# A change to a kernel

A Trainium2 kernel in raw Bass for eight cores. Each change is traced through the code before it is run; then its result is given, and at the end why.

## The inputs

From the reference program:

~~~python
D_MODEL = 1024
BATCH = 4
SEQ = 4096
DEPTH = 1
GRID_W = 64
NA_HEADS = 8
NA_HEAD_DIM = 64
NA_WIDTH = NA_HEADS * NA_HEAD_DIM
NA_WIN_ROWS = 8
NA_WIN_COLS = 16
F_GROUPS = 4
F_GROUP_DIM = 128
F_WIDTH = F_GROUPS * F_GROUP_DIM
MEM_TOKENS = 256
MEM_HEADS = 4
MEM_HEAD_DIM = 128
MEM_WIDTH = MEM_HEADS * MEM_HEAD_DIM
N_BRANCHES = 3
D_FF = 4 * D_MODEL
IN_WIDTH = 3 * NA_WIDTH + F_WIDTH + MEM_WIDTH + N_BRANCHES * D_MODEL
EPS = 1e-6
NEG_INF = -1e30
def setup_inputs(seed: int = 0) -> dict:
    key = jax.random.key(seed)
    ks = jax.random.split(key, 20)
    f32 = jnp.float32
    def w(k, shape, fan_in):
        return jax.random.normal(k, shape, f32) * (fan_in ** -0.5)
    def gain(k, n):
        return 1.0 + 0.02 * jax.random.normal(k, (n,), f32)
    return {
        "x": jax.random.normal(ks[0], (BATCH, SEQ, D_MODEL), f32),
        "mem": jax.random.normal(ks[1], (BATCH, MEM_TOKENS, D_MODEL), f32),
        "norm1_g": gain(ks[2], D_MODEL),
        "w_in": w(ks[3], (D_MODEL, IN_WIDTH), D_MODEL),
        "b_gate": 0.01 * jax.random.normal(ks[4], (N_BRANCHES * D_MODEL,), f32),
        "na_q_g": gain(ks[5], NA_HEAD_DIM),
        "na_k_g": gain(ks[6], NA_HEAD_DIM),
        "na_rpb": 0.1 * jax.random.normal(ks[7], (NA_HEADS, 2 * NA_WIN_ROWS - 1, 2 * NA_WIN_COLS - 1), f32),
        "w_na_o": w(ks[8], (NA_WIDTH, D_MODEL), NA_WIDTH),
        "w_f": w(ks[9], (F_WIDTH, D_MODEL), F_WIDTH),
        "mem_norm_g": gain(ks[10], D_MODEL),
        "w_mem_kv": w(ks[11], (D_MODEL, 2 * MEM_WIDTH), D_MODEL),
        "mem_q_g": gain(ks[12], MEM_HEAD_DIM),
        "mem_k_g": gain(ks[13], MEM_HEAD_DIM),
        "w_mem_o": w(ks[14], (MEM_WIDTH, D_MODEL), MEM_WIDTH),
        "w_out": w(ks[15], (D_MODEL, D_MODEL), D_MODEL),
        "norm2_g": gain(ks[16], D_MODEL),
        "w_ff1": w(ks[17], (D_MODEL, D_FF), D_MODEL),
        "w_ff2": w(ks[18], (D_FF, D_MODEL), D_FF),
    }
~~~

## The kernel

This version passes the check below. Parts that the changes do not touch are left out, as marked.

~~~python
from contextlib import ExitStack
import numpy as np
import ml_dtypes
import concourse.bass as bass
import concourse.mybir as mybir
from concourse.bass_utils import run_bass_kernel_spmd
F32 = mybir.dt.float32
BF16 = mybir.dt.bfloat16
AF = mybir.ActivationFunctionType
ALU = mybir.AluOpType
EPS = 1e-6
NEG = -1e30
D = 1024
SEQ = 4096
NOWN = 2048
NFR = 18
NE, NI = 16, 12
OCT = (((0, 24), (8, 16)), ((32, 56), (40, 48)))
def stored_tokens():
    pos = np.arange(4096)
    j, i = pos // 32, pos % 32
    side = np.where(j < 64, j // 8 % 2, j // 4 % 2)
    row = np.where(j < 64, j // 16 * 8 + j % 8, j // 8 * 4 + j % 4)
    return row, np.array(OCT)[side, i // 16, i % 2] + i % 16 // 2
def pair_column(i, side):
    return OCT[side][i // 16][i % 2] + i % 16 // 2
def column_place(col):
    for side in range(2):
        for half in range(2):
            for par in range(2):
                q = col - OCT[side][half][par]
                if 0 <= q < 8:
                    return side, 16 * half + 2 * q + par
def key_tiles(tl):
    if tl < 4:
        first = 0 if tl < 2 else 12
        return [first + c for c in ((3, 0, 1), (1, 2, 3))[tl % 2]] + ([16, 17] if tl >= 2 else [])
    rb, s = (tl - 4) // 4, tl % 4
    return [4 * b + c for b in (rb, rb + 1) for c in ((s - 1) % 4, s)]
def first_chunk(tl):
    return (0, 3, 6, 11)[tl] if tl < 4 else (0, 4, 8, 4)[tl % 4]
def tile_parts(tl):
    if tl < 4:
        return [(0 if tl < 2 else 7, 2 * (tl % 2) + n) for n in range(2)]
    rb, s = (tl - 4) // 4, tl % 4
    return [(2 * rb + 1, s), (2 * rb + 2, s)]
V_G1, V_G2, V_GM, V_BG, V_QG, V_KG, V_MQG, V_MKG = 0, 8, 16, 24, 48, 49, 50, 51
NVEC = 64
NBLK = 17
MEM_BLK = 5
def _mixed(*lists):
    return [it for its in zip(*lists) for it in its]
def _tb(kind, tb):
    return [(kind, tb, hp) for hp in range(4)]
def _vt(t0, n=4):
    return [("v", t, 0) for t in range(t0, t0 + n)]
_K1, _Q1, _K2, _Q2, _K3, _Q3 = _tb("k", 1), _tb("q", 1), _tb("k", 2), _tb("q", 2), _tb("k", 3), _tb("q", 3)
ITEMS = (_vt(0) + _tb("k", 0)[:3] + _vt(4, 1) + _tb("k", 0)[3:] + _vt(5, 1) + _tb("q", 0)[:2] + _vt(6, 1) + _tb("q", 0)[2:] + _vt(7, 1)
# ... lines 59 to 61 left out
NORMED = [i for i, it in enumerate(ITEMS) if it[0] in ("k", "q", "mk")]
UNIT = {i: u for u, i in enumerate(NORMED)}
NU1 = len(NORMED)
LAST_MEM = ITEMS.index(("mv", 1, 0))
LAST_Q = ITEMS.index(("q", 3, 3))
SLOTS = [("f", i) for i in range(30)] + [("q", 0), ("f", 30), ("q", 1), ("f", 31)]
SUMS_AFTER = {0: 1, 4: 2, 8: 3, 12: 4, 15: 5, 19: 6, 22: 7, 25: 8, 28: 9, 31: 10, 34: 11, 37: 12, 40: 13, 43: 14, 46: 15, 49: 16}
SQ_AFTER = {3: 2, 7: 3, 10: 4, **{i: n + 1 for i, n in SUMS_AFTER.items() if 4 <= n < NBLK - 1}}
CAST_AFTER = {1: 1, 7: 2}
WU_AFTER = (34, 41)
def h_block(n):
    return n if n < MEM_BLK else n - 1
def is_pair(it):
    return it[0] == "mk" or (it[0] == "k" and it[1] == 4)
BIAS_AT = len(ITEMS) - 4
def blocks_needed(it):
    kind, a, b = it
    if kind in ("mk", "mv"):
        return MEM_BLK + 1
    last = a // 2 if kind == "v" else min(2 * a + 1, 8)
    return (last if last < MEM_BLK else last + 1) + 1
SB = [0]
for _n in range(64):
    SB.append(SB[-1] + (len(key_tiles(_n % 16)) + 1) // 2)
SCORE_BANKS, OUT_BANKS = (0, 1, 2, 7), (3, 4)
def exp_groups(n):
    cnt, first = SB[n + 1] - SB[n], SB[n] % 4
    if first == 3:
        return [(0, 1), (1, cnt - 1)]
    return [(0, 2)] + [(2, 1)] * (cnt - 2)
H0, H1 = slice(0, 64), slice(64, 128)
HT_OFF = 0
R1_OFF = 32768
KT_OFF, VA_OFF, QT_OFF = R1_OFF, R1_OFF + 9216, R1_OFF + 18576
KM_OFF, VM_OFF = R1_OFF + 26768, R1_OFF + 27792
W0 = R1_OFF + 28816
ARENA = W0 + 43008
def build():
    nc = bass.Bass("TRN2", target_bir_lowering=False)
    def dram(n, s, d, kind="ExternalInput"):
        return nc.dram_tensor(n, s, d, kind=kind).ap()
# ... lines 103 to 121 left out
    def wview(w):
        return w.rearrange("(k p) c -> p k c", p=128)
    st = ExitStack()
    with st:
        def sb(n, s, d):
            return st.enter_context(nc.sbuf_tensor(n, s, d))
        def sem(n):
            return st.enter_context(nc.semaphore(n))
        ar = sb("arena", [128, ARENA], BF16)
        def reg(off, n):
            return ar[:, off:off + n]
        def regf(off, n):
            return ar[:, off:off + 2 * n].bitcast(F32)
# ... lines 135 to 139 left out
        psum = st.enter_context(nc.psum_tensor("psum", [128, 4096], F32))
        ps = [psum[:, 512 * i:512 * i + 512] for i in (0, 1, 2, 7, 4, 5, 6, 3)]
        psb = [p.bitcast(BF16) for p in ps]
        ident, blk64, ones, row_dft = cst[:, 0, :], cst[:, 1, :], cst[:, 2, :], cst[:, 3, :]
        HT = reg(HT_OFF, 32768).rearrange("p (k t) -> p k t", k=8)
        KT = reg(KT_OFF, 9216).rearrange("p (h t) -> p h t", h=4)
        Va = reg(VA_OFF, NFR * 520).rearrange("p (f h e) -> p f h e", f=NFR, h=8)
        QT = reg(QT_OFF, 8192).rearrange("p (h t) -> p h t", h=4)
# ... lines 148 to 161 left out
        Ur = [reg(W0 + 17664 + 512 * i, 512) for i in range(2)]
        Xr = [reg(W0 + 20480 + 512 * i, 512) for i in range(4)]
        wu = reg(W0 + 22528, 4096).rearrange("p (k c) -> p k c", k=8)
        wuf = regf(W0 + 26624, 2048).rearrange("p (k c) -> p k c", k=4)
# ... lines 166 to 170 left out
        XT = upper.rearrange("p k (j e) -> p k j e", j=4)
# ... lines 172 to 179 left out
        Z = reg(W0 + 16384, 8192).rearrange("p (m t) -> p m t", m=4)
# ... lines 181 to 195 left out
        w2s = [reg(o + 4096, 4096).rearrange("p (k c) -> p k c", k=4) for o in ffw]
        aTs = [upper[:, 4 * i:4 * i + 4, :] for i in range(2)]
        WORDER = ((2, 0), (1, 1), (0, 0))
        wst = [[regf(o + 4096 * h, 2048).rearrange("p (k c) -> p k c", k=8) for h in range(2)] for o in (W0 + 22528, QT_OFF)]
        def tile_of(tokens, f):
            return tokens[:, 256 * (f // 2) + f % 2:256 * (f // 2) + 256:2]
        def own_part(base, grp, s):
            o = base + 512 * (grp // 2) + 128 * (grp % 2)
            if s % 2:
                o += 128 * (s - 1)
                return oTf[:, o:o + 128].rearrange("p (r x) -> p r x", r=4)[:, :, 16:32]
            o, step = o + s // 2, 257 - s
            return oTf[:, o:o + 2 * step].rearrange("p (h z) -> p h z", h=2)[:, :, 0:128].rearrange("p h (r x) -> p h r x", r=4)[:, :, :, 0:16:2]
        def own_tile(base, tl):
            grp, c = tile_parts(tl)[0]
            o = base + 512 * (grp // 2) + 128 + 128 * (c - 1)
            return oTf[:, o:o + 768].rearrange("p (f z) -> p f z", f=2)[:, :, 0:128].rearrange("p f (r x) -> p f r x", r=4)[:, :, :, 16:32]
        def h_rows(k, r0, n):
            return HT[:, k, r0 * 64:(r0 + n) * 64]
        d_cst = sem("d_cst")
        d_x = [sem("d_x%d" % i) for i in range(3)]
        d_xa = [sem("d_xa%d" % i) for i in range(2)]
        d_wa, d_wb = [sem("d_wa%d" % i) for i in range(3)], [sem("d_wb%d" % i) for i in range(3)]
        v_cw, a_cw = sem("v_cw"), sem("a_cw")
        d_wkv, d_wu = sem("d_wkv"), sem("d_wu")
        a_warm = sem("a_warm")
        v_vec2, v_one = sem("v_vec2"), sem("v_one")
        a_sq, p_ss, a_ln, a_rs, v_h = sem("a_sq"), sem("p_ss"), sem("a_ln"), sem("a_rs"), sem("v_h")
        p_it, v_it = sem("p_it"), sem("v_it")
        f_sq, f_s, f_ln, f_ex = sem("f_sq"), sem("f_s"), sem("f_ln"), sem("f_ex")
        v_wu, g_qz, g_qc = sem("v_wu"), sem("g_qz"), sem("g_qc")
        d_nabe, a_nabe = sem("d_nabe"), sem("a_nabe")
        d_nabi, a_nabi = [sem("d_nabi%d" % i) for i in range(2)], sem("a_nabi")
        p_s, a_e, v_pm, p_o = sem("p_s"), sem("a_e"), sem("v_pm"), sem("p_o")
        v_r, v_on, p_ot, a_ot = sem("v_r"), sem("v_on"), sem("p_ot"), sem("a_ot")
        p_u, v_u, p_x, a_x = sem("p_u"), sem("v_u"), sem("p_x"), sem("a_x")
        d_xo = [sem("d_xo%d" % i) for i in range(4)]
        d_xt, d_tab, p_z, az, vz = sem("d_xt"), sem("d_tab"), sem("p_z"), sem("a_z"), sem("v_z")
        d_wmq, p_mq, v_mq = sem("d_wmq"), sem("p_mq"), sem("v_mq")
        m_cp, m_sq, m_s, m_ln, m_ex = sem("m_cp"), sem("m_sq"), sem("m_s"), sem("m_ln"), sem("m_ex")
        p_ms, a_me, p_mo, p_md = sem("p_ms"), sem("a_me"), sem("p_mo"), sem("p_md")
        a_ml, a_mx, v_mo = sem("a_ml"), sem("a_mx"), sem("v_mo")
        d_wf, d_cwf, p_wf, v_wf = sem("d_wf"), sem("d_cwf"), sem("p_wf"), sem("v_wf")
        d_wg, d_wout = [sem("d_wg%d" % i) for i in range(2)], sem("d_wout")
        p_g, p_y, a_g, v_m = sem("p_g"), sem("p_y"), sem("a_g"), sem("v_m")
        d_xr = [sem("d_xr%d" % i) for i in range(4)]
        p_x1, v_x1 = sem("p_x1"), sem("v_x1")
        n_sq, n_s, n_ln, n_rs, v_ht = sem("n_sq"), sem("n_s"), sem("n_ln"), sem("n_rs"), sem("v_ht")
        d_w1, d_w2 = [sem("d_w1_%d" % i) for i in range(2)], [sem("d_w2_%d" % i) for i in range(2)]
        p_f1, a_rl, a_at, p_f2, v_f2, d_y = sem("p_f1"), sem("a_rl"), sem("a_at"), sem("p_f2"), sem("v_f2"), sem("d_y")
        FOLD = {0: [(0, 0), (1, 1)], 1: [(2, 2), (3, 3)], 2: [(0, 4), (1, 5), (2, 6), (3, 7)], 3: [(1, 8), (2, 9), (3, 10)]}
        FOLD_FIRST, FOLD_AT = {16: (1,), 18: (5,), 19: (7,)}, {15: (0,), 16: (2,), 17: (3, 4), 18: (6,)}
        FOLD_BANK = (5, 5, 5, 6, 5, 6, 5, 6)
        ZUSE = [(0, 0, "a"), (1, 0, "v"), (2, 64, "v"), (2, 0, "v"), (3, 64, "a")]
        RING = (0, 1, 5, 6, 2, 3, 7, 4)
        def z_bank(q):
            return ps[RING[q % 8]]
        def query_bank(i):
            return ps[i - 2 if i in (2, 3) else 5]
        def score_bank(m, c):
            return ps[(2, 7)[c] if m == 0 else c]
        BR = (0, 2, 1)
        def gate_banks(idx):
            return ps[RING[(2 * idx + 4) % 8]], ps[RING[(2 * idx + 5) % 8]]
        def z_taken(e, q):
            b, i = q // 5, q % 5
            if ZUSE[i][2] == "a":
                e.wait_ge(az, 2 * b + (1 if i == 0 else 2))
            else:
                e.wait_ge(vz, 3 * b + i)
        def sync_prog(e):
            def load_w(n):
                wi, stage = WORDER[n]
                e.dma_start(out=wst[stage][0], in_=wqkv_d[wi, 0]).then_inc(d_wa[wi], 16)
                e.dma_start(out=wst[stage][1], in_=wqkv_d[wi, 1]).then_inc(d_wb[wi], 16)
            def load_halves(n):
                e.dma_start(out=xb[n][:, 0:1024], in_=xt_d[n][:, 0:1024]).then_inc(d_xa[n], 16)
                e.dma_start(out=xb[n][:, 1024:2048], in_=xt_d[n][:, 1024:2048]).then_inc(d_x[n], 16)
            def load_block(n):
                src = memt_d if n == MEM_BLK else xt_d[h_block(n)]
                e.dma_start(out=xb[n % 3], in_=src).then_inc(d_x[n % 3], 16)
            e.dma_start(out=cst[:], in_=cst_d).then_inc(d_cst, 16)
            e.dma_start(out=vec[:], in_=vecs_d).then_inc(d_cst, 16)
            load_halves(0)
            load_w(0)
            load_halves(1)
            load_w(1)
            load_block(2)
            e.wait_ge(v_cw, 1)
            e.wait_ge(a_cw, 1)
            load_w(2)
            for n in range(3, NBLK):
                e.wait_ge(v_h, 8 * (n - 2))
                load_block(n)
            for i in range(32):
                e.wait_ge(a_x, i + 1)
                for c2 in range(2):
                    e.dma_start(out=xsc_d[pair_column(i, c2)].rearrange("a j e -> (a j) e"), in_=Xr[i % 4][c2 * 64:(c2 + 1) * 64, :]).then_inc(d_xo[i % 4], 16)
            e.wait_ge(v_pm, 64)
            e.dma_start(out=ftab, in_=tab_d).then_inc(d_tab, 16)
            e.wait_ge(p_o, 64)
            e.dma_start(out=cwf, in_=cwf_d).then_inc(d_cwf, 16)
            for s in range(4):
                e.wait_ge(d_xo[s], 32 * 8)
            e.wait_ge(p_u, 32)
            for a in range(2):
                e.dma_start(out=upper[a * 64:(a + 1) * 64], in_=xsc_d[:, a].rearrange("c (k j) e -> c k (j e)", k=8)).then_inc(d_xt, 16)
            def load_x(tb):
                for h in range(2):
                    e.dma_start(out=x1[tb][:, :, h * 256:(h + 1) * 256], in_=xt_d[2 * tb + h].rearrange("p (k t) -> p k t", k=8)).then_inc(d_xr[tb], 16)
            e.wait_ge(v_mo, 16)
            load_x(0)
            e.wait_ge(p_y, 96)
            for tb in range(1, 4):
                load_x(tb)
            for i in range(32):
                tb, d = i // 8, i % 8
                if d % 2 == 1 and i < 30:
                    e.wait_ge(v_f2, 7 * 32 + i + 1)
                    e.dma_start(out=y[tb, :, d - 1:d + 1, :], in_=x1[tb][:, d - 1:d + 1, :]).then_inc(d_y, 16)
                elif i >= 30:
                    e.wait_ge(v_f2, 7 * 32 + i + 1)
                    e.dma_start(out=y[tb, :, d, :], in_=x1[tb][:, d, :]).then_inc(d_y, 16)
            e.wait_ge(d_y, 17 * 16)
        def gpsimd_prog(e):
            def square(i):
                if i == 0:
                    e.wait_ge(v_pm, 52)
                e.wait_ge(m_cp, i + 1)
                if i >= 2:
                    e.wait_ge(m_s, i - 1)
                e.tensor_tensor(out=msq[i % 2], in0=mtq[i % 3], in1=mtq[i % 3], op=ALU.mult).then_inc(m_sq, 1)
# ... lines 328 to 406 left out
        def wait_bank_read(e, g):
            grp, i = g // 48, g % 48
            if i < 16:
                e.wait_ge(a_rl, 16 * grp + i + 1)
            else:
                e.wait_ge(v_f2, 32 * grp + i - 16 + 1)
        def ff_bank(g):
            return ps[RING[(g + 6) % 8]]
        def out_bank(w):
            return ps[RING[(4 + w % 6) % 8]]
        def sums_bank(tb):
            return ps[RING[2 + tb % 2]]
        def merged_mul(idx):
            return (idx // 3) * 5 + (1, 2, 4)[idx % 3]
        def tensor_prog(e):
            def token_sums(n):
# ... lines 423 to 429 left out
                for k in range(8):
                    if n < 2 and k == 4:
                        e.wait_ge(a_sq, 2 * n + 2)
                    ins = e.matmul(out, lhsT=ones, rhs=sq[n % 2][:, k * 256:(k + 1) * 256], start=(k == 0), stop=(k == 7))
                ins.then_inc(p_ss, 1)
            def head_sums(i):
                u = UNIT[i]
                if u >= 2:
                    e.wait_ge(f_ln, u - 1)
                e.wait_ge(f_sq, u + 1)
                mat = ones if ITEMS[i][0] == "mk" else blk64
                e.matmul(ps[5 + u % 2][:], lhsT=mat, rhs=hsq[u % 2], start=True, stop=True).then_inc(f_s, 1)
            def wait_weights(kind, half):
                if kind == "q":
                    e.wait_ge(v_cw, 3 + half)
                else:
                    e.wait_ge((v_cw, a_cw)[half], "vk".index(kind) + 1)
            def project_half(i, half):
                wait_weights("v", half)
                cols = slice(256 * half, 256 * half + 256)
                for k in range(8):
                    if i == 0 and half == 0:
                        e.wait_ge(v_h, k + 1)
                    ins = e.matmul(ps[i][:, cols], lhsT=tile_of(HT[:, k, :], i), rhs=wqkv[2][:, k, cols], start=(k == 0), stop=(k == 7))
                if half == 1:
                    ins.then_inc(p_it, 1)
# ... lines 456 to 470 left out
                        for k in range(8):
                            if kind == "mk":
                                ins = e.matmul(half, lhsT=wkv[:, k, n * 128:(n + 1) * 128], rhs=hm[:, k, :], start=(k == 0), stop=(k == 7))
                            else:
                                ins = e.matmul(half, lhsT=wqkv[1][:, k, n * 128:(n + 1) * 128], rhs=h_rows(k, 32, 4), start=(k == 0), stop=(k == 7))
                    ins.then_inc(p_it, 1)
                    return
                for k in range(8):
                    if kind == "v":
                        ins = e.matmul(out, lhsT=tile_of(HT[:, k, :], a), rhs=wqkv[2][:, k, :], start=(k == 0), stop=(k == 7))
                    elif kind == "mv":
                        ins = e.matmul(out, lhsT=hm[:, k, a * 128:(a + 1) * 128], rhs=wkv[:, k, 512:1024], start=(k == 0), stop=(k == 7))
                    else:
                        w = wqkv["qkv".index(kind)][:, k, b * 128:(b + 1) * 128]
                        ins = e.matmul(out, lhsT=w, rhs=h_rows(k, 8 * a, 8), start=(k == 0), stop=(k == 7))
                ins.then_inc(p_it, 1)
            e.wait_ge(d_cst, 32)
            token_sums(0)
            project_half(0, 0)
            project_half(1, 0)
            for i in range(len(ITEMS)):
                if i < 2:
                    project_half(i, 1)
                else:
                    project(i)
                if i - 1 in UNIT:
                    head_sums(i - 1)
                if i in SUMS_AFTER:
                    token_sums(SUMS_AFTER[i])
            def slot_in(t, half):
                kind, i = SLOTS[t]
                out = ps[5 + t % 2][:]
                if half == 0 and t >= 2:
                    was, n = SLOTS[t - 2]
                    if was == "f":
                        e.wait_ge(a_x, n + 1)
                    else:
                        e.wait_ge(m_ln, n + 1)
                if kind == "q" and half == 0:
                    e.wait_ge(d_wmq, 16)
                for k in range(4 * half, 4 * half + 4):
                    if kind == "f":
                        ins = e.matmul(out, lhsT=HT[:, k, i:4096:32], rhs=wu[:, k, :], start=(k == 0), stop=(k == 7))
                    else:
                        ins = e.matmul(out, lhsT=wmq[:, k, 0:128], rhs=h_rows(k, 8 * i, 8), start=(k == 0), stop=(k == 7))
                if half == 1:
                    ins.then_inc(p_u if kind == "f" else p_mq, 1)
            def slot_out(t):
                kind, i = SLOTS[t]
                out = ps[5 + t % 2][:]
                if kind == "f":
                    e.wait_ge(v_u, i + 1)
                    e.matmul(out, lhsT=row_dft, rhs=Ur[i % 2], start=True, stop=True).then_inc(p_x, 1)
                else:
                    e.wait_ge(m_sq, i + 1)
                    e.matmul(out, lhsT=ones, rhs=msq[i % 2], start=True, stop=True).then_inc(m_s, 1)
            def scores(n):
                hp, tl = n // 16, n % 16
                tiles = key_tiles(tl)
                if tl == 0:
                    e.wait_ge(g_qc, 2 * hp + 2)
                for j, f in enumerate(tiles):
                    use = SB[n] + j // 2
                    if j % 2 == 0 and use >= 4:
                        e.wait_ge(a_e, use - 3)
                    ins = e.matmul(ps[SCORE_BANKS[use % 4]][:, (j % 2) * 256:(j % 2) * 256 + 256], lhsT=tile_of(KT[:, hp, :], f),
                                   rhs=qzz[hp % 2][:, tl].rearrange("p h q -> p (h q)"), start=True, stop=True)
                    if j % 2 == 1 or j == len(tiles) - 1:
                        ins.then_inc(p_s, 1)
            def outputs(n):
                hp, tl, par = n // 16, n % 16, n % 2
                tiles = key_tiles(tl)
                e.wait_ge(v_pm, n + 1)
                if n >= 2:
                    e.wait_ge(a_ot, n - 1)
                for hh in range(2):
                    for j, f in enumerate(tiles):
                        ins = e.matmul(ps[OUT_BANKS[par]][:, hh * 65:(hh + 1) * 65], lhsT=PTm[n % 3][:, j * 256 + hh * 128:j * 256 + (hh + 1) * 128],
                                       rhs=Va[:, f, 2 * hp + hh, :], start=(j == 0), stop=(j == len(tiles) - 1))
                ins.then_inc(p_o, 1)
            def turn_outputs(n):
                par = n % 2
                e.wait_ge(v_on, n + 1)
                e.transpose(out=psb[OUT_BANKS[par]][:, 512:640], in_=onb[par][:], identity=ident).then_inc(p_ot, 1)
            def query_projection(i):
                h, tb = i // 4, i % 4
                if i in (2, 3):
                    e.wait_ge(a_e, SB[63])
                elif i == 4:
                    e.wait_ge(m_ln, 2)
                else:
                    e.wait_ge(m_cp, i)
                for k in range(8):
                    ins = e.matmul(query_bank(i)[:], lhsT=wmq[:, k, h * 128:(h + 1) * 128], rhs=h_rows(k, 8 * tb, 8), start=(k == 0), stop=(k == 7))
                ins.then_inc(p_mq, 1)
# ... lines 566 to 586 left out
            for s in range(68):
# ... lines 588 to 593 left out
                if s in (64, 65):
                    query_projection(s - 62)
                if s % 2 == 0 and s // 2 < 34 and SLOTS[s // 2][0] == "f":
                    slot_out(s // 2)
                if 3 <= s < 67:
                    turn_outputs(s - 3)
                if s % 2 == 1 and s // 2 < 34 and SLOTS[s // 2][0] == "q":
                    slot_out(s // 2)
            def column_dft(q):
                b, (m, c0, _) = q // 5, ZUSE[q % 5]
                if q == 0:
                    e.wait_ge(d_tab, 16)
                    e.wait_ge(d_xt, 32)
                    e.wait_ge(a_me, 32)
                elif q == 2:
                    e.wait_ge(v_wf, 8)
                elif q == 4:
                    e.wait_ge(a_ml, 15)
                elif q == 5:
                    e.wait_ge(v_mo, 15)
                elif q == 6:
                    e.wait_ge(a_ml, 16)
                elif q == 7:
                    e.wait_ge(v_mo, 16)
                if q >= 8:
                    z_taken(e, q - 8)
                pos = z_bank(q)[:].rearrange("p (w j) -> p w j", j=16)
                for jj in range(8):
                    out = pos[:, :, jj:16 - jj:15 - 2 * jj].rearrange("p w h -> p h w")
                    ins = e.matmul(out, lhsT=XT[:, 2 * b + jj // 4, jj % 4, m * 128:(m + 1) * 128],
                                   rhs=ftab[:, 8 * b + jj, c0:c0 + 64].rearrange("p (h w) -> p h w", h=2), start=True, stop=True)
                ins.then_inc(p_z, 1)
            e.wait_ge(a_e, SB[64])
            for i in range(2, 20):
                if 3 <= i < 15:
                    query_projection(i + 1)
                for q in FOLD_FIRST.get(i, ()):
                    fold_wf(q)
                if 3 <= i < 17:
                    u = i - 1
                    if u == 2:
                        e.wait_ge(a_x, 32)
                    else:
                        e.wait_ge(m_ln, u)
                    e.wait_ge(m_sq, u + 1)
                    e.matmul(ps[6][:], lhsT=ones, rhs=msq[u % 2], start=True, stop=True).then_inc(m_s, 1)
                if i == 19:
                    column_dft(0)
                    column_dft(1)
                if i >= 4:
                    m, h = i - 4, (i - 4) // 4
                    if m >= 2:
                        e.wait_ge(v_mo, m - 1)
                        e.wait_ge(a_ml, m - 1)
                    else:
                        e.wait_ge(a_ot, 64)
                    for c in range(2):
                        e.wait_ge(a_me, 2 * m + c + 1)
                        ins = e.matmul(ps[3 + m % 2][:], lhsT=vm[:, c, h * 128:(h + 1) * 128], rhs=pt[(2 * m + c) % 4], start=(c == 0), stop=(c == 1))
                    ins.then_inc(p_mo, 1)
                    for c in range(2):
                        ins = e.matmul(ps[(2, 7)[m % 2]][:], lhsT=ones, rhs=pt[(2 * m + c) % 4], start=(c == 0), stop=(c == 1))
                    ins.then_inc(p_md, 1)
                if 2 <= i < 18:
                    m, h = i - 2, (i - 2) // 4
                    e.wait_ge(v_mq, m + 1)
                    if m == 1:
                        e.wait_ge(m_cp, 4)
                    elif m >= 2:
                        e.wait_ge(a_me, 2 * m)
                    for c in range(2):
                        e.matmul(score_bank(m, c)[:], lhsT=kmT[:, h, c * 128:(c + 1) * 128], rhs=mqb[m % 2], start=True, stop=True).then_inc(p_ms, 1)
                for q in FOLD_AT.get(i, ()):
                    fold_wf(q)
            for q in range(2, 20):
                column_dft(q)
            for dc in range(8):
# ... lines 671 to 698 left out
            def norm_sums(w):
                tb, d = w // 8, w % 8
                if d == 0 and tb >= 2:
                    e.wait_ge(n_ln, tb - 1)
                elif w == 0:
                    e.wait_ge(a_g, 96)
                elif w == 8:
                    e.wait_ge(v_m, 160)
                e.wait_ge(n_sq, w + 1)
                e.matmul(sums_bank(tb)[:], lhsT=ones, rhs=nsq[w % 4], start=(d == 0), stop=(d == 7)).then_inc(n_s, 1)
# ... lines 709 to 724 left out
            for grp in range(8):
                s = grp % 2
                e.wait_ge(d_w1[s], 16 * (grp // 2 + 1))
                for i in range(16):
# ... lines 729 to 742 left out
                    ins.then_inc(p_f1, 1)
                    if grp == 0 and i < 2:
                        norm_sums(30 + i)
                e.wait_ge(d_w2[s], 16 * (grp // 2 + 1))
# ... lines 747 to 755 left out
        def scalar_prog(e):
            def token_squares(n):
                if n < 2:
                    e.wait_ge(d_xa[n], 16)
                    e.activation(out=sq[n][:, 0:1024], in_=xb[n][:, 0:1024], func=AF.Square).then_inc(a_sq, 1)
                    e.wait_ge(d_x[n], 16)
                    e.activation(out=sq[n][:, 1024:2048], in_=xb[n][:, 1024:2048], func=AF.Square).then_inc(a_sq, 1)
                    return
                e.wait_ge(d_x[n % 3], 16 * (n // 3 + 1))
                if n >= 2:
                    e.wait_ge(p_ss, n - 1)
                e.activation(out=sq[n % 2], in_=xb[n % 3], func=AF.Square).then_inc(a_sq, 1)
            def token_rstd(n):
                e.wait_ge(p_ss, n + 1)
                if n >= 2:
                    e.wait_ge(v_h, 8 * (n - 1))
                r = rs[n % 2]
                e.activation(out=r, in_=ps[7][:, (n % 2) * 256:(n % 2) * 256 + 256], func=AF.Ln, scale=1.0 / D, bias=EPS).then_inc(a_ln, 1)
                e.wait_ge(a_ln, n + 1)
                e.activation(out=r, in_=r, func=AF.Exp, scale=-0.5).then_inc(a_rs, 1)
            def head_squares(i):
                u = UNIT[i]
                e.wait_ge(p_it, i + 1)
                if u >= 2:
                    e.wait_ge(f_s, u - 1)
                e.activation(out=hsq[u % 2], in_=ps[i % 5][:], func=AF.Square).then_inc(f_sq, 1)
            def head_rstd(i):
                u, t = UNIT[i], tf[UNIT[i] % 2]
                inv = 1.0 / 128 if ITEMS[i][0] == "mk" else 1.0 / 64
                e.wait_ge(f_s, u + 1)
                if u >= 2:
                    e.wait_ge(v_it, NORMED[u - 2] + 1)
                e.activation(out=t, in_=ps[5 + u % 2][:], func=AF.Ln, scale=inv, bias=EPS).then_inc(f_ln, 1)
                e.wait_ge(f_ln, u + 1)
                e.activation(out=t, in_=t, func=AF.Exp, scale=-0.5).then_inc(f_ex, 1)
            def cast_w(n):
                wi, stage = WORDER[n]
                e.wait_ge(d_wb[wi], 16)
                e.activation(out=wqkv[wi][:, :, 256:512], in_=wst[stage][1], func=AF.Copy).then_inc(a_cw, 1)
            def bias_exp_edge(hp, piece):
                if piece == 0:
                    e.wait_ge(d_nabe, 16 * (hp + 1))
                c = slice(8 * piece, 8 * piece + 8)
                e.activation(out=nabe[:, c, :], in_=nabe[:, c, :], func=AF.Exp).then_inc(a_nabe, 1)
            def bias_exp(hp, piece):
                if piece == 0:
                    e.wait_ge(d_nabi[hp % 2], 16 * (hp // 2 + 1))
                c = slice(8 * piece, 8 * piece + 8)
                e.activation(out=nabi[hp % 2][:, c, :], in_=nabi[hp % 2][:, c, :], func=AF.Exp).then_inc(a_nabi, 1)
# ... lines 805 to 810 left out
            for i in range(len(ITEMS)):
# ... lines 812 to 815 left out
                if i in SUMS_AFTER:
                    token_rstd(SUMS_AFTER[i])
                if i in CAST_AFTER and CAST_AFTER[i] == 1:
                    cast_w(1)
                if i in SQ_AFTER:
# ... lines 821 to 823 left out
            def query_ln(u):
                t1 = mtf[u % 2]
                if u >= 2:
                    e.wait_ge(v_mq, u - 1)
                e.wait_ge(m_s, u + 1)
                e.activation(out=t1, in_=ps[5 if u < 2 else 6][:], func=AF.Ln, scale=1.0 / 128, bias=EPS).then_inc(m_ln, 1)
            def query_rstd(u):
                t1 = mtf[u % 2]
                e.wait_ge(m_ln, u + 1)
                e.activation(out=t1, in_=t1, func=AF.Exp, scale=-0.5).then_inc(m_ex, 1)
            for s in range(68):
                if s == 62:
                    query_ln(0)
                if s >= 4:
                    n = s - 4
                    hp, tl, par = n // 16, n % 16, n % 2
                    e.wait_ge(p_ot, n + 1)
                    if tl >= 4 and tl % 2:
                        ins = e.activation(out=own_tile(2048 * hp, tl), in_=psb[OUT_BANKS[par]][:, 512:640].rearrange("p (f r x) -> p f r x", f=2, r=4),
                                           func=AF.Copy)
                    for half, (grp, c) in enumerate(tile_parts(tl) if tl < 4 or tl % 2 == 0 else ()):
                        dst = own_part(2048 * hp, grp, c)
                        src = psb[OUT_BANKS[par]][:, 512 + 64 * half:576 + 64 * half]
                        src = src.rearrange("p (r x) -> p r x", r=4) if c % 2 else src.rearrange("p (h r x) -> p h r x", h=2, r=4)
                        ins = e.activation(out=dst, in_=src, func=AF.Copy)
                    ins.then_inc(a_ot, 1)
                if s < 64:
                    n, tl, par = s, s % 16, s % 2
                    nb = len(key_tiles(tl))
                    if n >= 2:
                        e.wait_ge(v_pm, n - 1)
                    for bi, cnt in exp_groups(n):
                        use = SB[n] + bi
                        ncol = min(512 * cnt, (nb - 2 * bi) * 256)
                        at = 512 * (use % 4)
                        e.wait_ge(p_s, use + cnt)
                        e.activation(out=PTr[par][:, bi * 512:bi * 512 + ncol], in_=psum[:, at:at + ncol], func=AF.Exp).then_inc(a_e, cnt)
                if s == 62:
                    query_rstd(0)
                if s == 66:
                    query_ln(1)
                    query_rstd(1)
                if s % 2 == 1 and s // 2 < 34 and SLOTS[s // 2][0] == "f":
                    i = SLOTS[s // 2][1]
                    e.wait_ge(p_x, i + 1)
                    if i >= 4:
                        e.wait_ge(d_xo[i % 4], 32 * (i // 4))
                    e.activation(out=Xr[i % 4], in_=ps[5 + s // 2 % 2][:], func=AF.Copy).then_inc(a_x, 1)
                if s < 3:
                    bias_exp(0, s)
                if s // 16 < 3 and s % 16 in (6, 8):
                    bias_exp(s // 16 + 1, s % 16 // 2 - 3)
                if s in (16, 32, 48):
                    bias_exp(s // 16, 2)
                if s // 16 < 3 and s % 16 in (10, 12, 14, 15):
                    bias_exp_edge(s // 16 + 1, (10, 12, 14, 15).index(s % 16))
            for i in range(3, 21):
                if i < 19:
                    m = i - 3
                    if m == 0:
                        e.wait_ge(p_u, 32)
                    if m >= 2:
                        e.wait_ge(p_md, m - 1)
                    for c in range(2):
                        e.wait_ge(p_ms, 2 * m + c + 1)
                        e.activation(out=pt[(2 * m + c) % 4], in_=score_bank(m, c)[:], func=AF.Exp).then_inc(a_me, 1)
                if i >= 5:
                    m = i - 5
                    t = mtf[2 + m % 2]
                    if m >= 2:
                        e.wait_ge(v_mo, m - 1)
                    e.wait_ge(p_md, m + 1)
                    e.activation(out=t, in_=ps[(2, 7)[m % 2]][:], func=AF.Ln).then_inc(a_ml, 1)
                    e.wait_ge(a_ml, m + 1)
                    e.activation(out=t, in_=t, func=AF.Exp, scale=-1.0).then_inc(a_mx, 1)
                if i < 17:
                    query_ln(i - 1)
                    query_rstd(i - 1)
# ... lines 902 to 917 left out
            def norm_rstd(tb):
                r = nrs[tb % 2]
                if tb >= 2:
                    e.wait_ge(v_ht, 8 * (tb - 1))
                e.wait_ge(n_s, 8 * tb + 8)
                e.activation(out=r, in_=sums_bank(tb)[:], func=AF.Ln, scale=1.0 / D, bias=EPS).then_inc(n_ln, 1)
                e.wait_ge(n_ln, tb + 1)
                e.activation(out=r, in_=r, func=AF.Exp, scale=-0.5).then_inc(n_rs, 1)
            for w in range(32):
# ... lines 927 to 930 left out
                e.activation(out=nsq[w % 4], in_=x1[tb][:, d, :], func=AF.Square).then_inc(n_sq, 1)
                if d == 3 and tb >= 1:
                    norm_rstd(tb - 1)
            norm_rstd(3)
# ... lines 935 to 948 left out
        def column_copies(op, b, m, bank, np_, kw):
            pr = slice(0, np_ if np_ else 128)
            src = bank[pr, :].rearrange("p (b r j) -> p b r j", b=4, j=16)
            dst = Z[pr, m, :].rearrange("p (b h r x) -> p b h r x", b=4, h=2, r=8)
            for lo, n, col in ((0, 8, 8 * b), (8, 7, 57 - 8 * b), (15, 1, 64 - 8 * b if b else 32)):
                side, x = column_place(col)
                yield op(out=dst[:, :, side, :, x:x + 2 * n - 1:2], in_=src[:, :, :, lo:lo + n], **kw)
        def vector_prog(e):
            def token_scale(n):
                e.wait_ge(a_rs, n + 1)
                gcol = V_GM if n == MEM_BLK else V_G1
                b = h_block(n)
                for k in range(8):
                    dst = hm[:, k, :] if n == MEM_BLK else HT[:, k, 256 * b:256 * b + 256]
                    e.scalar_tensor_tensor(out=dst, in0=xb[n % 3][:, k * 256:(k + 1) * 256], scalar=vec[:, gcol + k:gcol + k + 1],
                                           in1=rs[n % 2], op0=ALU.mult, op1=ALU.mult).then_inc(v_h, 1)
# ... lines 965 to 999 left out
            def fold_wu(half):
                e.wait_ge(d_wu, 16 * (half + 1))
                w = wu[:, 4 * half:4 * half + 4, :]
                A, B = wuf[:, :, 0:256], wuf[:, :, 256:512]
                A4, B4 = A.rearrange("p k (g i) -> p k g i", g=4), B.rearrange("p k (g i) -> p k g i", g=4)
                e.tensor_tensor(out=w[:, :, 0:256], in0=A, in1=B, op=ALU.add).then_inc(v_wu, 1)
                e.tensor_tensor(out=w[:, :, 260:512].rearrange("p k (g i) -> p k g i", g=4), in0=A4[:, :, :, 1:64], in1=B4[:, :, :, 1:64], op=ALU.subtract).then_inc(v_wu, 1)
                e.wait_ge(v_wu, 4 * half + 1)
                e.tensor_copy(out=w[:, :, 0:256:64], in_=A[:, :, 0:256:64]).then_inc(v_wu, 1)
                e.tensor_copy(out=w[:, :, 256:260], in_=B[:, :, 0:256:64]).then_inc(v_wu, 1)
            def cast_w(n):
                wi, stage = WORDER[n]
                e.wait_ge(d_wa[wi], 16)
                e.tensor_copy(out=wqkv[wi][:, :, 0:256], in_=wst[stage][0]).then_inc(v_cw, 1)
                if n == 2:
                    e.wait_ge(d_wb[wi], 16)
                    e.tensor_copy(out=wqkv[wi][:, :, 256:512], in_=wst[stage][1]).then_inc(v_cw, 1)
            cast_w(0)
            token_scale(0)
            for i in range(len(ITEMS)):
                if i - 1 in UNIT:
                    take(i - 1)
                if i not in UNIT:
                    take(i)
                if i in SUMS_AFTER:
                    token_scale(SUMS_AFTER[i])
                if i in CAST_AFTER:
                    cast_w(CAST_AFTER[i])
                if i in WU_AFTER:
                    fold_wu(WU_AFTER.index(i))
            def copy_mem_queries(i, bank):
                e.wait_ge(p_mq, i + 1)
                if i >= 3:
                    e.wait_ge(m_sq, i - 2)
                    e.wait_ge(v_mq, i - 2)
                e.tensor_copy(out=mtq[i % 3], in_=bank[:]).then_inc(m_cp, 1)
            def scale_mem_queries(u):
                e.wait_ge(m_ex, u + 1)
                if u >= 2:
                    e.wait_ge(p_ms, 2 * (u - 1))
                e.wait_ge(m_cp, u + 1)
                e.scalar_tensor_tensor(out=mqb[u % 2], in0=mtq[u % 3], scalar=vec2[:, 1:2], in1=mtf[u % 2], op0=ALU.mult, op1=ALU.mult).then_inc(v_mq, 1)
            for s in range(67):
                if s % 2 == 0 and SLOTS[s // 2][0] == "q":
                    copy_mem_queries(SLOTS[s // 2][1], ps[5 + s // 2 % 2])
                elif s % 2 == 0:
                    i = SLOTS[s // 2][1]
                    e.wait_ge(p_u, i + 1)
                    if i >= 2:
                        e.wait_ge(p_x, i - 1)
                    e.tensor_copy(out=Ur[i % 2], in_=ps[5 + s // 2 % 2][:]).then_inc(v_u, 1)
                if s >= 3:
                    n = s - 3
                    par = n % 2
                    pov = ps[OUT_BANKS[par]][:, 0:130].rearrange("p (h e) -> p h e", h=2)
                    e.wait_ge(p_o, n + 1)
                    e.reciprocal(out=rc[:, 2 * par:2 * par + 2], in_=pov[:, :, 64]).then_inc(v_r, 1)
                    if n >= 2:
                        e.wait_ge(p_ot, n - 1)
                    e.wait_ge(v_r, n + 1)
                    e.tensor_tensor(out=onb[par][:].rearrange("p (h d) -> p h d", h=2), in0=pov[:, :, 0:64],
                                    in1=rc[:, 2 * par:2 * par + 2].unsqueeze(2).to_broadcast([128, 2, 64]), op=ALU.mult).then_inc(v_on, 1)
                if s < 64:
                    n, hp, tl, par = s, s // 16, s % 16, s % 2
                    nb, c0 = len(key_tiles(tl)), first_chunk(tl)
                    if tl < 4:
                        bias = nabe
                        e.wait_ge(a_nabe, 4 * hp + 4)
                    else:
                        bias = nabi[hp % 2]
                        e.wait_ge(a_nabi, 3 * hp + 3)
                    e.wait_ge(a_e, SB[n + 1])
                    if n >= 3:
                        e.wait_ge(p_o, n - 2)
                    e.tensor_tensor(out=PTm[n % 3][:, 0:nb * 256], in0=PTr[par][:, 0:nb * 256],
                                    in1=bias[:, 2 * c0:2 * (c0 + nb), :].rearrange("p c q -> p (c q)"), op=ALU.mult).then_inc(v_pm, 1)
                if s == 64:
                    scale_mem_queries(0)
                if s in (65, 66):
                    copy_mem_queries(s - 63, query_bank(s - 63))
            scale_mem_queries(1)
            def store_wf(q):
                m, half = q // 2, q % 2
                e.wait_ge(p_wf, q + 1)
                e.tensor_copy(out=Wf2[:, m, half * 512:(half + 1) * 512], in_=ps[FOLD_BANK[q]][:]).then_inc(v_wf, 1)
            for i in range(3, 21):
                for q in FOLD_FIRST.get(i, ()) if i < 19 else ():
# ... lines 1087 to 1124 left out
            def normed(tb, d):
                e.wait_ge(n_rs, tb + 1)
                e.scalar_tensor_tensor(out=h2T[:, d, tb * 512:(tb + 1) * 512], in0=x1[tb][:, d, :], scalar=vec[:, V_G2 + d:V_G2 + d + 1],
                                       in1=nrs[tb % 2], op0=ALU.mult, op1=ALU.mult).then_inc(v_ht, 1)
            for w in range(32):
# ... lines 1130 to 1133 left out
                e.tensor_tensor(out=x1[tb][:, d, :], in0=out_bank(w)[:], in1=x1[tb][:, d, :], op=ALU.add).then_inc(v_x1, 1)
                if tb >= 1 and d >= 4:
                    normed(tb - 1, 2 * d - 8)
                    normed(tb - 1, 2 * d - 7)
# ... lines 1138 to 1149 left out
            def _(e):
                tensor_prog(e)
            @block.scalar
            def _(e):
                scalar_prog(e)
            @block.vector
            def _(e):
                vector_prog(e)
            @block.gpsimd
            def _(e):
                gpsimd_prog(e)
            @block.sync
            def _(e):
                sync_prog(e)
    return nc
def _grid_rows(hf):
    r = np.arange(64)
    return r if hf == 0 else 63 - r
def _part_tokens(grp, s):
    base, r = 512 * (grp // 2) + 128 * (grp % 2), np.arange(4)
    if s % 2:
        return (base + 128 * (s - 1) + 32 * r[:, None] + 16 + np.arange(16)[None, :]).reshape(64)
    side = np.arange(2)[:, None, None]
    return (base + 256 * side + 32 * r[None, :, None] + 2 * np.arange(8)[None, None, :] + (s // 2 + side) % 2).reshape(64)
# ... lines 1174 to 1194 left out
def _bf16(a):
    return np.ascontiguousarray(a.astype(np.float32)).astype(ml_dtypes.bfloat16)
def _row_dft(hf):
    out = np.zeros((64, 2, 2, 2, 32))
    r, j = _grid_rows(hf)[:, None], np.arange(32)[None, :]
    ang = 2.0 * np.pi * ((r * j) % 64) / 64.0
    im = -np.sin(ang)
    im[:, 0] = np.where(r[:, 0] % 2 == 0, 1.0, -1.0)
    for c in range(2):
        out[:, c, c, 0] = np.cos(ang)
        out[:, c, c, 1] = im
    row, col = stored_tokens()
    return out[row[::32], col[::32] // 32].reshape(128, 128)
# ... lines 1208 to 1223 left out
def _fold_tables():
    m = np.arange(128)
    nrm = 1.0 / np.sqrt(4096.0 * 128.0)
    full = np.zeros((4, 128, 512))
    for g in range(4):
        for i in range(64):
            full[g, :, g * 64 + i] = np.cos(2.0 * np.pi * ((m * i) % 128) / 128.0) * nrm
        full[g, :, 256 + g] = np.where(m % 2 == 0, 1.0, -1.0) * nrm
        for i in range(1, 64):
            full[g, :, 260 + g * 63 + i - 1] = np.sin(2.0 * np.pi * ((m * i) % 128) / 128.0) * nrm
    pick = [(0, 0), (1, 0), (2, 1), (3, 1), (0, 2), (1, 2), (2, 2), (3, 2), (1, 3), (2, 3), (3, 3)]
    return _bf16(np.stack([full[g][:, c * 128:(c + 1) * 128] for g, c in pick], axis=1))
def _consts(hf):
    c = np.zeros((128, 4, 128))
    c[:, 0] = np.eye(128)
    c[:64, 1, :64] = 1.0
    c[64:, 1, 64:] = 1.0
    c[:, 2] = 1.0
    c[:, 3] = _row_dft(hf)
    return _bf16(c)
def _vecs(norm1_g, norm2_g, mem_norm_g, b_gate, na_q_g, na_k_g, mem_q_g, mem_k_g):
    v = np.zeros((128, NVEC), np.float32)
    v[:, V_G1:V_G1 + 8] = np.asarray(norm1_g, np.float32).reshape(8, 128).T
    v[:, V_G2:V_G2 + 8] = np.asarray(norm2_g, np.float32).reshape(8, 128).T
    v[:, V_GM:V_GM + 8] = np.asarray(mem_norm_g, np.float32).reshape(8, 128).T
    v[:, V_BG:V_BG + 24] = np.asarray(b_gate, np.float32).reshape(24, 128).T
    v[:, V_QG] = np.tile(np.asarray(na_q_g, np.float32), 2)
    v[:, V_KG] = np.tile(np.asarray(na_k_g, np.float32), 2)
    v[:, V_MQG] = np.asarray(mem_q_g, np.float32)
    v[:, V_MKG] = np.asarray(mem_k_g, np.float32)
    return v
def _chunks(w):
    return np.ascontiguousarray(w.reshape(-1, 128, w.shape[1]).transpose(1, 0, 2))
# ... lines 1257 to 1293 left out
_NC_CACHE = {}
# ... lines 1295 to 1308 left out
~~~

## The check

Each version is built for the chip and then run in the instruction-level simulator with its race detector on. The run must end, and the outputs must be finite and agree with the reference within bounds. A version can fail by a data race, a semaphore race, a deadlock, NaN or inf, wrong values, a read of memory that it has not written, or a refusal by the build. The simulator fills memory that was never written with NaN and refuses most reads of bytes that still belong to an earlier tile.

## Change 1, to the kernel above

~~~diff
--- before.py
+++ after.py
@@ -228,7 +228,8 @@
         d_nabi, a_nabi = [sem("d_nabi%d" % i) for i in range(2)], sem("a_nabi")
         p_s, a_e, v_pm, p_o = sem("p_s"), sem("a_e"), sem("v_pm"), sem("p_o")
         v_r, v_on, p_ot, a_ot = sem("v_r"), sem("v_on"), sem("p_ot"), sem("a_ot")
-        p_u, v_u, p_x, a_x = sem("p_u"), sem("v_u"), sem("p_x"), sem("a_x")
+        p_u, v_u, p_x = sem("p_u"), sem("v_u"), sem("p_x")
+        a_x, v_x = sem("a_x"), sem("v_x")
         d_xo = [sem("d_xo%d" % i) for i in range(4)]
         d_xt, d_tab, p_z, az, vz = sem("d_xt"), sem("d_tab"), sem("p_z"), sem("a_z"), sem("v_z")
         d_wmq, p_mq, v_mq = sem("d_wmq"), sem("p_mq"), sem("v_mq")
@@ -263,6 +264,8 @@
                 e.wait_ge(az, 2 * b + (1 if i == 0 else 2))
             else:
                 e.wait_ge(vz, 3 * b + i)
+        def x_taken(e, i):
+            e.wait_ge((a_x, v_x)[i % 2], i // 2 + 1)
         def sync_prog(e):
             def load_w(n):
                 wi, stage = WORDER[n]
@@ -288,7 +291,7 @@
                 e.wait_ge(v_h, 8 * (n - 2))
                 load_block(n)
             for i in range(32):
-                e.wait_ge(a_x, i + 1)
+                x_taken(e, i)
                 for c2 in range(2):
                     e.dma_start(out=xsc_d[pair_column(i, c2)].rearrange("a j e -> (a j) e"), in_=Xr[i % 4][c2 * 64:(c2 + 1) * 64, :]).then_inc(d_xo[i % 4], 16)
             e.wait_ge(v_pm, 64)
@@ -503,7 +506,7 @@
                 if half == 0 and t >= 2:
                     was, n = SLOTS[t - 2]
                     if was == "f":
-                        e.wait_ge(a_x, n + 1)
+                        x_taken(e, n)
                     else:
                         e.wait_ge(m_ln, n + 1)
                 if kind == "q" and half == 0:
@@ -632,7 +635,8 @@
                 if 3 <= i < 17:
                     u = i - 1
                     if u == 2:
-                        e.wait_ge(a_x, 32)
+                        x_taken(e, 30)
+                        x_taken(e, 31)
                     else:
                         e.wait_ge(m_ln, u)
                     e.wait_ge(m_sq, u + 1)
@@ -863,7 +867,7 @@
                 if s == 66:
                     query_ln(1)
                     query_rstd(1)
-                if s % 2 == 1 and s // 2 < 34 and SLOTS[s // 2][0] == "f":
+                if s % 2 == 1 and s // 2 < 34 and SLOTS[s // 2][0] == "f" and SLOTS[s // 2][1] % 2 == 0:
                     i = SLOTS[s // 2][1]
                     e.wait_ge(p_x, i + 1)
                     if i >= 4:
@@ -1048,6 +1052,12 @@
                     if i >= 2:
                         e.wait_ge(p_x, i - 1)
                     e.tensor_copy(out=Ur[i % 2], in_=ps[5 + s // 2 % 2][:]).then_inc(v_u, 1)
+                if s % 2 == 1 and s // 2 < 34 and SLOTS[s // 2][0] == "f" and SLOTS[s // 2][1] % 2 == 1:
+                    i = SLOTS[s // 2][1]
+                    e.wait_ge(p_x, i + 1)
+                    if i >= 4:
+                        e.wait_ge(d_xo[i % 4], 32 * (i // 4))
+                    e.tensor_copy(out=Xr[i % 4], in_=ps[5 + s // 2 % 2][:]).then_inc(v_x, 1)
                 if s >= 3:
                     n = s - 3
                     par = n % 2
~~~

### Trace

1. Hunks, in order.
- Semaphores: `a_x` stays and `v_x` is added.
- `x_taken(e, i)` waits on `a_x` for even i and on `v_x` for odd i, at `i // 2 + 1`.
- `sync_prog`: the store loop over 32 chunks waits through `x_taken(e, i)`; it reads `Xr[i % 4]`.
- `slot_in`: reuse of PSUM `ps[5 + t % 2]` waits through `x_taken(e, n)`.
- The tensor loop at u == 2: `a_x >= 32` becomes `x_taken(e, 30)` and `x_taken(e, 31)`, guarding `ps[6]`.
- Scalar: the copy `ps[5 + s // 2 % 2]` to `Xr[i % 4]` now runs for even i only.
- Vector: a new `tensor_copy` of the same form for odd i, incrementing `v_x`, placed between the Ur copy and the output normalisation in `for s in range(67)`.

2. Counts of `x_taken`. i = 0 waits `a_x >= 1`, i = 1 waits `v_x >= 1`, i = 16 waits `a_x >= 9`, i = 30 waits `a_x >= 16`, i = 31 waits `v_x >= 16`. Each semaphore is incremented by one engine, in increasing i. With 16 even and 16 odd chunks, the needed totals are 16 and 16. The mapping agrees, provided that each engine really runs all 16 copies.

3. Legality of the new copy. `tensor_copy(out=Xr[i % 4], in_=ps[...][:])` reads fp32 PSUM and writes bf16 SBUF. VectorE can read PSUM, as the Trainium skill states on its PSUM page, and there is a single PSUM input. Source and destination are both [128, 512]. Chunks 1, 3, 5, ... use Xr slots 1 and 3; even chunks on ScalarE use 0 and 2. No slot is written by two engines.

4. First trips on VectorE. At s = 0, SLOTS[0] = ("f", 0): the Ur copy waits `p_u >= 1` and gives `v_u = 1`. At s = 1, i = 0 is even, so the new branch is skipped; ScalarE does it. At s = 2, i = 1: `v_u = 2`. At s = 3, i = 1: VectorE waits `p_x >= 2` and writes Xr[1], then `v_x = 1`. Could this wait block the engine that feeds it? TensorE issues `slot_out(1)` in its s = 2 iteration, after `v_u >= 2`, which VectorE gave at s = 2. `slot_out(1)` comes before the first `turn_outputs(s - 3)`, which TensorE runs at s = 3, so it does not need VectorE's s = 3 work. Lines 588 to 593 of the loop are left out, so what precedes there cannot be shown in full; the printed lines show no cycle.

5. Middle trip, i = 17, t = 17, s = 35. VectorE waits `p_x >= 18` and `d_xo[1] >= 32 * 4 = 128`. Chunks 1, 5, 9, 13 each add 2 * 16 = 32 on `d_xo[1]`, so 128 means that all four have landed; chunk 17's own stores cannot add early, since they wait `v_x >= 9`, which this copy gives. The Xr overwrite is therefore ordered behind the stores. The sync queue reaches chunk 13 after chunks 0 to 12, and those depend on earlier copies only.

6. PSUM reuse. `slot_in(19)` writes `ps[6]` after SLOTS[17] = ("f", 17): `x_taken(e, 17)` waits `v_x >= 9`, the increment just described. `slot_in(18)` waits `a_x >= 9`, given by ScalarE for i = 16. Does the parity of i match the engine after the q slots enter? The helper uses the chunk number, not the slot number, so ("f", 30) at slot 31 waits for ScalarE although its bank is `ps[6]`. The mapping holds. `slot_in(33)` waits `a_x >= 16` for chunk 30.

7. Last trips. SLOTS has 30 entries for f0 to f29 at t = 0 to 29, then t = 30 ("q", 0), t = 31 ("f", 30), t = 32 ("q", 1), t = 33 ("f", 31). The copy out of slot t sits at odd s = 2t + 1.
- f29: t = 29, s = 59, VectorE, `v_x` becomes 15 (odd chunks 1 to 29 are fifteen).
- f30: t = 31, s = 63, ScalarE, `a_x` becomes 16.
- f31: t = 33, s = 67, and 31 is odd, so VectorE must run it at s = 67.

8. Does VectorE reach s = 67? Its loop is `for s in range(67):`, so s runs 0 to 66. The scalar loop that did this copy before is `for s in range(68):`, and it does reach 67. The moved branch for f31 is therefore never emitted on VectorE. On ScalarE at s = 67, `SLOTS[s // 2][1] % 2 == 0` is false for 31, so it is not emitted there either. `v_x` ends at 15.

9. Could another printed line supply the sixteenth increment? The only `then_inc(v_x, 1)` is the new copy; the name is created by this diff, so the left-out old lines cannot hold it. After the loop VectorE goes to `scale_mem_queries(1)` and then the fold and memory stages, with no Xr copy.

10. Who waits on it. `sync_prog` at i = 31 waits `v_x >= 16`: the sync queue stops before the last store, so it never issues the loads of `ftab`, `cwf` and `upper`. TensorE at i = 4 of `for i in range(2, 20)`, where u = i - 1... for i = 3, u = 2: it waits `x_taken(e, 31)` and stops before the `m_s` matmul for u = 2. Neither wait can be met on any schedule. ScalarE then blocks at `query_ln(2)` on `m_s >= 3`, and the kernel cannot end.

11. Correction to step 10: the trip is i = 3, since `3 <= i < 17` begins there with u = 2; the mention of i = 4 was wrong. The conclusion stands.

12. Is a different failure met before that? Up to chunk 30 the banks and Xr slots are guarded by steps 5 and 6. The unwritten chunk 31 in Xr[3] is never read, because its store is behind the unmet wait; `ps[6]` is not overwritten by the u = 2 sums, which are behind the same wait. So no stale read or race arises in the tail from the missing copy.

13. Weighing. One fault is certain on every schedule: the copy for chunk 31 falls at s = 67, outside VectorE's `range(67)`, while sync and TensorE wait for `v_x >= 16` with only 15 increments in the program. The forecast is that instructions wait for ever.

Verdict before the run: it deadlocks (chance of passing: 2 in 100).

### Result

The version deadlocked.

~~~text
DeadlockException: Deadlock detected!
simulate(): machine quiescent with 5 timeline(s) still parked — deadlock:
  Core 0: PE is stuck at I-2576 (EventSemaphore, just before kernel.py:643): v_x (Sem150) is 15 and must be >= 16. Everything found on this core that adds to it has run; DVE I-10435 (TensorCopy, kernel.py:1060) is the last in program order.
  Core 0: SP is stuck at I-12462 (EventSemaphore, just before kernel.py:296): v_x (Sem150) is 15 and must be >= 16. Everything found on this core that adds to it has run; DVE I-10435 (TensorCopy, kernel.py:1060) is the last in program order.
  Core 0: PL is stuck at I-12250 (EventSemaphore, just before kernel.py:330): m_s (Sem165) is 2 and must be >= 3. PE I-2578 (Matmult, kernel.py:643) would add 1, but comes 2 instructions after I-2576, where PE is stuck; 13 more instructions would add to it.
  Core 0: DVE is stuck at I-10522 (EventSemaphore, just before kernel.py:1045): m_ex (Sem167) is 2 and must be >= 3. ACT I-8215 (Activation, kernel.py:837) would add 1, but comes 3 instructions after I-8212, where ACT is stuck; 13 more instructions would add to it.
  Core 0: ACT is stuck at I-8212 (EventSemaphore, just before kernel.py:833): m_s (Sem165) is 2 and must be >= 3. PE I-2578 (Matmult, kernel.py:643) would add 1, but comes 2 instructions after I-2576, where PE is stuck; 13 more instructions would add to it.
~~~

## Trying a fix

Step 8 found this fault. PE and SP wait for `v_x` (Sem150) at 16 and it stays at 15, because chunk 31 falls at s = 67 and VectorE runs `for s in range(67)`. A repair must supply that copy alone, without a 65th output normalisation.

~~~diff
--- before.py
+++ after.py
@@ -1044,5 +1044,5 @@
                 e.wait_ge(m_cp, u + 1)
                 e.scalar_tensor_tensor(out=mqb[u % 2], in0=mtq[u % 3], scalar=vec2[:, 1:2], in1=mtf[u % 2], op0=ALU.mult, op1=ALU.mult).then_inc(v_mq, 1)
-            for s in range(67):
+            for s in range(68):
                 if s % 2 == 0 and SLOTS[s // 2][0] == "q":
                     copy_mem_queries(SLOTS[s // 2][1], ps[5 + s // 2 % 2])
@@ -1059,5 +1059,5 @@
                         e.wait_ge(d_xo[i % 4], 32 * (i // 4))
                     e.tensor_copy(out=Xr[i % 4], in_=ps[5 + s // 2 % 2][:]).then_inc(v_x, 1)
-                if s >= 3:
+                if 3 <= s < 67:
                     n = s - 3
                     par = n % 2
~~~

At s = 67 VectorE now emits only the copy of chunk 31. Its waits can be met: `slot_out(33)` follows `v_u` at 32, given at s = 66, and seven earlier chunks bring `d_xo[3]` to 224. The new bound keeps `p_o` from being awaited at 65. The risk is a left-out reader that still expects 32 counts on `a_x`, or a buffer there that relied on ScalarE's order; the printed reuses are guarded. Chance of passing: 88 in 100.

The patched version passed the check.

The run confirms that the lengthened loop and the bounded output stage together end the deadlock; neither hunk ran alone, and the patched version was not run on a chip. The patch cures the fault and gives up no part of the change. The left-out reader that the forecast feared did not fail the check. The copy could also stand after VectorE's loop, before `scale_mem_queries(1)`.

## Why change 1 failed

The deciding rule is that a wait above the sum of all increments in the program can never be met, whatever the schedule. It comes from the code and the message. Before the change one engine made all the copies: ScalarE's `for s in range(68):` reaches the last slot, and its test took odd and even chunks alike. A chip would hang too: the Trainium skill's page on hangs lists unsatisfiable semaphore waits as a cause.

The trace in hindsight. The forecast was right, and for the real cause, which steps 7 to 9 found.

Step 10 has a false trip, "TensorE at i = 4": u = 2 comes at i = 3, as step 11 corrects. Its three blocked queues (sync, TensorE, ScalarE) match the message, which adds Pool on `m_s` and DVE on `m_ex`.

Step 4 partly rested on the left-out lines 588 to 593. The patched version settles that doubt for the simulator, since it runs the moved copies without a cycle.

To carry over. When work is moved from one engine's loop to another's, compare the two loops' last trips and count the increments against the largest wait. If the receiving loop is lengthened, check that its other stages are bounded for the added trip.
